# A change to a kernel

A Trainium2 kernel in Tile. Each change is traced through the code before it is run; then its result is given, and at the end why.

## The inputs

From the reference program:

~~~python
D_MODEL = 1024
BATCH = 1
SEQ = 256
DEPTH = 2
GRID_W = 64
CTX_LEN = 256
N_MIXERS = 2
N_LRU_LAYERS = (DEPTH + N_MIXERS - 1) // N_MIXERS
N_ATTN_LAYERS = DEPTH // N_MIXERS
D_RNN = D_MODEL
N_LRU_BLOCKS = 8
LRU_BLOCK = D_RNN // N_LRU_BLOCKS
CONV_W = 4
LRU_C = 8.0
HEAD_DIM = 64
N_HEADS = D_MODEL // HEAD_DIM
N_KV_HEADS = 4
KV_GROUP = N_HEADS // N_KV_HEADS
ROPE_THETA = 10000.0
Q_BLOCK = 128
N_EXPERTS = 16
N_EXPERT_GROUPS = 4
EXPERTS_PER_GROUP = N_EXPERTS // N_EXPERT_GROUPS
TOP_K = 2
EXPERT_FF = 512
N_MOD = 6
EPS = 1e-6
kernel_name = "hybrid_rglru_gqa_grouped_moe_dit"
~~~

The reference program's inputs, by name, type and shape:

~~~text
x: float32 [1, 256, 1024]
c: float32 [1, 1024]
ctx: float32 [1, 256, 1024]
c_ctx: float32 [1024]
ada_w: float32 [2, 1024, 6144]
ada_b: float32 [2, 6144]
norm_mix_w: float32 [2, 1024]
norm_ffn_w: float32 [2, 1024]
lru_in_w: float32 [1, 1024, 2048]
lru_conv_w: float32 [1, 4, 1024]
lru_conv_b: float32 [1, 1024]
lru_gate_a_w: float32 [1, 2, 8, 128, 128]
lru_gate_a_b: float32 [1, 2, 1024]
lru_gate_x_w: float32 [1, 2, 8, 128, 128]
lru_gate_x_b: float32 [1, 2, 1024]
lru_lambda: float32 [1, 2, 1024]
lru_out_w: float32 [1, 1024, 1024]
attn_qkv_w: float32 [1, 1024, 1536]
attn_q_norm_w: float32 [1, 64]
attn_k_norm_w: float32 [1, 64]
attn_o_w: float32 [1, 1024, 1024]
router_w: float32 [1024, 16]
router_b: float32 [16]
moe_w1: float32 [2, 16, 1024, 512]
moe_w3: float32 [2, 16, 1024, 512]
moe_w2: float32 [2, 16, 512, 1024]
~~~

## The kernel

This version passes the check below. Parts that the changes do not touch are left out, as marked.

~~~python
import itertools
from contextlib import ExitStack
import concourse.bass as bass
import concourse.tile as tile
from concourse import mybir
from concourse._compat import with_exitstack
F32 = mybir.dt.float32
F32R = mybir.dt.float32r
BF16 = mybir.dt.bfloat16
I32 = mybir.dt.int32
AF = mybir.ActivationFunctionType
ALU = mybir.AluOpType
AX = mybir.AxisListType
ET = mybir.EngineType
D = 1024
NK = 8
E = 16
FF = 512
# ... lines 19 to 21 left out
AHEAD = 4
FAR = 8192
LEAD = 4
QT = 8
NV = 5
EARLY = [[(0, 4), (0, 5)], [(0, 6), (0, 7)], [(0, 8), (0, 9)], [(1, 0), (1, 1)], [(1, 2), (1, 3)], [(1, 4), (1, 5)],
# ... lines 28 to 36 stand in the diff
C_J = 145
C_CG = 148
# ... lines 39 to 49 stand in the diff
                  lru_lambda, lru_out_w, attn_qkv_w, attn_q_norm_w, attn_k_norm_w, attn_o_w,
                  router_w, router_b, moe_w1, moe_w3, moe_w2, cf, out, dbg=None):
    nc = tc.nc
    PSUM = bass.MemoryType.PSUM
    cp = ctx.enter_context(tc.tile_pool(reuse_waits="tile", name="const", bufs=1))
    wp = ctx.enter_context(tc.tile_pool(reuse_waits="tile", name="weights", bufs=NW))
# ... lines 56 to 60 left out
    dp = ctx.enter_context(tc.tile_pool(reuse_waits="tile", name="dram", bufs=1, space=bass.MemoryType.DRAM))
    def bank(name="bank"):
        if "spare" in banks:
            return banks["spare"]()
        return banks["pool"].tile([128, 512], F32, tag="bank", name=name)
    def show(name, ap):
        if dbg is not None and name in dbg:
            nc.gpsimd.dma_start(dbg[name], ap)
    late = {}
# ... lines 70 to 76 stand in the diff
        jobs.append((key, parts))
    def send(pool=wp):
# ... lines 79 to 84 stand in the diff
        if key[0] in ("w1", "w2", "w3") and key[2] >= FIRST:
            i, k = key[1:]
            if (i, k) not in wanted:
                cnk, eok = counts[i]
                wanted[i, k] = (nc.values_load(cnk[0:1, k:k + 1], engines=[ET.SP], min_val=0, max_val=512),
                                nc.values_load(eok[0:1, k:k + 1], engines=[ET.SP], min_val=0, max_val=E - 1))
            kw["cond"] = wanted[i, k][0] > 0
            parts = [(0, 4096, parts(wanted[i, k][1]))]
        for lo, hi, src in parts:
            dst = t[:, lo:hi]
            nd = len(src.shape)
            if nd == 3:
                dst = dst.rearrange("p (a b) -> p a b", a=src.shape[1])
            if nd == 3:
                m = src.shape[1] // 2
                pieces = [(dst[:, :m], src[:, :m]), (dst[:, m:], src[:, m:])]
            for d1, s1 in pieces:
                ins = nc.sync.dma_start(d1, s1, **kw)
                if state.get("after") is not None and state["held"] < AHEAD:
                    state["held"] += 1
                    tc.add_manual_dep(ins.ins, state["after"].ins.name, mybir.DependencyInfo(
                        mybir.DependencyClass.Sync, mybir.DependencyReason.DATA), reason="reads before loads")
                if len(issued) >= AHEAD:
                    tc.add_manual_dep(ins.ins, issued[-AHEAD].ins.name, mybir.DependencyInfo(
                        mybir.DependencyClass.Sync, mybir.DependencyReason.DATA), reason="few loads in flight")
                issued.append(ins)
        live[key] = t, pool
    def take(key):
        return live[key][0]
    def done(key, more=True):
        pool = live.pop(key)[1]
        if more and (pool is not state.get("brief") or state["sent"] < LAST):
            send(pool)
    def mm3(pb, wh, wl, xh, xl, start, stop):
        nc.tensor.matmul(pb, wh, xh, start=start, stop=False, skip_group_check=True)
        nc.tensor.matmul(pb, wh, xl, start=False, stop=False, skip_group_check=True)
        nc.tensor.matmul(pb, wl, xh, start=False, stop=stop, skip_group_check=True)
    def ada_job(i, n):
        add_job(("ada", i, n), [(0, 4096, kview(ada_w[i], n * 512, n * 512 + 512))])
    for n in range(4):
        ada_job(0, n)
    iw = lru_in_w[0]
# ... lines 127 to 132 left out
                (2048, 4096, lru_gate_x_w[0].rearrange("d n p e -> p (d n) e")),
            ])
        for t in LATE[h]:
            ada_job(*t)
    for h in range(2):
        add_job(("out", h), [(0, 4096, kview(lru_out_w[0], h * 512, h * 512 + 512))])
    def moe_jobs(i):
        for e in range(E):
            for name, w, d in (("w1", moe_w1, 0), ("w3", moe_w3, 0), ("w2", moe_w2, 1)):
                for k in [e - d] + ([e] if d and e == E - 1 else []):
                    if 0 <= k < FIRST:
                        add_job((name, i, k), [(0, 4096, w[i, k].rearrange("(k p) f -> p k f", p=128))])
                    elif k >= FIRST:
                        add_job((name, i, k), lambda r, w=w: w[i, bass.ds(r, 1)].rearrange("o (k p) f -> p (o k) f", p=128))
    for t in sum(FILL[:2], []):
        ada_job(*t)
    moe_jobs(0)
    LAST = [key for key, _ in jobs].index(("w1", 0, E - 2))
# ... lines 151 to 157 left out
    cst = cp.tile([128, C_N], F32, name="cst")
    nc.scalar.dma_start(cst[:, 0:128], cf[:, 0:128])
    ident = cst[:, C_ID:C_ID + 128]
# ... lines 161 to 163 left out
    ip = init.enter_context(tc.tile_pool(reuse_waits="tile", name="init", bufs=1, side="right"))
# ... lines 165 to 170 left out
    for _ in range(NW):
        send()
    v1 = ip.tile([128, 128], F32, name="v1")
    v2 = ip.tile([128, 128], F32, name="v2")
    nc.gpsimd.memset(v2, 0.0)
    def rows(t, at, src):
        n = src.shape[0]
        nc.gpsimd.dma_start(t[at:at + n, :], src)
# ... lines 179 to 211 left out
    io_b = cp.tile([128, 256], BF16, name="io_b")
# ... lines 213 to 223 left out
        for dst, at in ((lt_b, C_LT), (io_b, C_IO), (dup_b, C_DUP)):
# ... lines 225 to 227 left out
    adx = ctx.enter_context(tc.tile_pool(reuse_waits="tile", name="adx", bufs=2))
    def ada_mm(i, n, more=True, ra=None):
        w = take(("ada", i, n)).rearrange("p (k f) -> p k f", k=NK)
        pa = bank()
# ... lines 232 to 260 left out
    def spread(dst, v, j, halves=range(2)):
# ... lines 262 to 311 left out
        pr = bank()
# ... lines 313 to 318 left out
    class Router:
        def __init__(self, i, chunks, pool):
            self.i, self.chunks, self.pool = i, chunks, pool
            C = len(chunks)
            self.conds = sorted({a // 2 for a in chunks})
            self.hr = dp.tile([128 * C, D], F32, name=f"hr{i}")
            self.yr = yr0 if i == 0 else out[0]
            self.lg = cp.tile([128, C, E], F32, name=f"lg{i}")
            self.gm, self.ab, self.bb = {}, {}, {}
            self.plain = len(self.conds) == 1
            for j in self.conds:
                self.gm[j] = pool.tile([128, D], F32, name=f"gm{j}", bufs=1)
                if self.plain:
                    continue
                self.ab[j] = pool.tile([128, D], F32, name=f"ab{j}", bufs=1)
                self.bb[j] = pool.tile([128, D], F32, name=f"bb{j}", bufs=1)
# ... lines 335 to 377 left out
        def turn(self, n, s):
            if s == 0:
                self.xT[n] = self.pool.tile([128, D], F32, tag="xT", name="xT", bufs=1)
            pb = bank()
            for k in range(4):
                kk = 4 * s + k
                nc.tensor.transpose(pb[:, k * 128:(k + 1) * 128], xr[:, self.chunks[n], kk * 128:(kk + 1) * 128], ident)
            if s == 0:
                nc.scalar.activation(self.xT[n][:, 0:512], pb, AF.Copy)
            else:
                nc.vector.tensor_copy(self.xT[n][:, 512:1024], pb)
        def scaled(self, dst, pb, s, vector=False):
# ... lines 390 to 403 left out
    def project_out(R, src, key, fill=()):
        C = len(R.chunks)
# ... lines 406 to 450 left out
    with tc.tile_pool(reuse_waits="tile", name="big0", bufs=1) as bp:
        hctx = ExitStack()
        hctx.enter_context(tc.manual_schedule(engines={ET.Pool}))
# ... lines 454 to 476 left out
        with tc.tile_pool(reuse_waits="tile", name="n0", bufs=2) as n0, \
# ... lines 478 to 493 left out
        with tc.tile_pool(reuse_waits="tile", name="m0", bufs=1) as mp:
# ... lines 495 to 583 left out
        with tc.tile_pool(reuse_waits="tile", name="o0", bufs=2) as op:
# ... lines 585 to 591 left out
    def moe(R, after=None):
        with ExitStack() as ctx2:
            if after is not None:
                state["brief"] = ctx2.enter_context(tc.tile_pool(reuse_waits="tile", name="weights0", bufs=1))
                send(state["brief"])
            moe_(R, ctx2.enter_context(tc.tile_pool(reuse_waits="tile", name=f"route{R.i}", bufs=1, side="right")),
# ... lines 598 to 603 left out
    def moe_(R, rp, early):
        i, chunks, conds, hr, yr, lg = R.i, R.chunks, R.conds, R.hr, R.yr, R.lg
        C = len(chunks)
        T = 128 * C
        NX = 3
        def places():
            xg = [rp.tile([128, D], F32, name=f"xg{a}") if i == 0 or a == 2 else xr[:, a, :] for a in range(NX)]
            xh = rp.tile([128, D], F32, name="xh")
            sx = [rp.tile([128, FF], F32, name=f"sx{a}") if i == 0 or a > 1 else None for a in range(4)]
            ys = [rp.tile([128, D], F32, name=f"y{a}") for a in range(3)] if i == 0 else [xr[:, 2 + a, :] for a in range(2)]
# ... lines 614 to 616 left out
        if i == 0:
            xg, xh, sx, ys = places()
        with tc.tile_pool(reuse_waits="tile", name=f"r{i}", bufs=1) as q:
# ... lines 620 to 636 left out
            def ranks(v, n, name):
# ... lines 638 to 640 left out
                gt = small([128, n, 4, 2, 4], name + "g")
# ... lines 642 to 673 left out
            cn = rp.tile([128, E], I32, name="cn")
# ... lines 675 to 679 left out
            nc.vector.tensor_copy(cn, pcn[:, 0:E])
            nc.vector.tensor_copy(cnf, pcn[:, 0:E])
            show(f"cn{i}", cn)
            gate = rp.tile([128, C, E], F32, name="gate")
            def values(lo, hi, gv):
                for s in range(3):
                    nc.vector.tensor_copy(V[:, :, lo:hi, 2 + s], gv[:, :, lo:hi])
                    if s < 2:
                        nc.vector.tensor_sub(gv[:, :, lo:hi], gv[:, :, lo:hi], V[:, :, lo:hi, 2 + s])
            def gates():
                nc.vector.tensor_reduce(mx, pm.rearrange("p (c e) -> p c e", c=C), AX.X, ALU.add)
                nc.vector.reciprocal(mx, mx)
                nc.vector.tensor_mul(gate, pm.rearrange("p (c e) -> p c e", c=C), mx.unsqueeze(2).to_broadcast([128, C, E]))
                values(0, FIRST, gate)
        if i == 1:
            R.gf = rp.tile([128, D], F32, name="gf")
            xg, xh, sx, ys = places()
        ps1v = ps1.rearrange("p (c e) -> p c e", c=C)
        work = ExitStack()
        wk = work.enter_context(tc.tile_pool(reuse_waits="tile", name=f"moe{i}", bufs=2))
        banks["ctx"].close()
        mp = work.enter_context(tc.tile_pool(reuse_waits="tile", name=f"psm{i}", bufs=2, space=PSUM))
# ... lines 702 to 756 stand in the diff
        def gather(dst, idx, rows=128):
            nc.gpsimd.indirect_dma_start(out=dst[0:rows, :], out_offset=None, in_=hr[:, :],
                                         in_offset=bass.IndirectOffsetOnAxis(ap=idx[0:rows, :], axis=0),
                                         bounds_check=T - 1, oob_is_err=False)
        def turn(src, act=True):
            for s in range(2):
                pb = mbank("tp", 2)
                for k in range(4):
                    kk = 4 * s + k
                    nc.tensor.transpose(pb[:, k * 128:(k + 1) * 128], src[:, kk * 128:(kk + 1) * 128], ident)
                dst = src[:, 512 * s:512 * s + 512]
                if R.plain:
                    R.scaled(dst, pb, s, s == 1)
                elif act:
                    nc.scalar.activation(dst, pb, AF.Copy)
                else:
                    nc.vector.tensor_copy(dst, pb)
        def up(b, hT, W1, W3, s):
            hT = hT.rearrange("p (k t) -> p k t", k=NK)
            p1, p3 = mbank("up", 2), mbank("up", 2)
            for pw, W in ((p1, W1), (p3, W3)):
                at = 0
                for v, t0, _ in BLOCKS[b][1]:
                    G, Tn, fg = 1 << v, 128 >> v, FF >> v
                    for k in range(NK):
                        for g in range(G):
                            nc.tensor.matmul(pw[g * Tn:(g + 1) * Tn, at:at + fg], hT[:, k, t0:t0 + Tn],
                                             W[:, k, g * fg:(g + 1) * fg], start=k == 0, stop=k == NK - 1,
                                             skip_group_check=True)
                    at += fg
            nc.scalar.activation(s[:, 0:at], p1[:, 0:at], AF.Silu)
            nc.vector.tensor_mul(s[:, 0:at], s[:, 0:at], p3[:, 0:at])
        def flip(b, s, tag="pa"):
            fg = sum(FF >> v for v, _, _ in BLOCKS[b][1])
            pa = mbank(tag, 1 if tag == "pa" else 2)
            for q in range(fg // 128):
                nc.tensor.transpose(pa[:, q * 128:(q + 1) * 128], s[:, q * 128:(q + 1) * 128], ident)
            for lo in range(0, fg, 256):
                nc.vector.tensor_copy(s[:, lo:min(fg, lo + 256)], pa[:, lo:min(fg, lo + 256)])
        def row(e, b, bk):
            return ys[(e + b) % 2] if i or b == 0 else ys[2]
        def down(bk, aT, W2, ls, b, e):
            y, yo, ao = row(e, b, bk), 0, 0
            for v, _, z in BLOCKS[bk][1]:
                G, Tn, nq, dg = 1 << v, 128 >> v, 4 >> v, D >> v
                order = sorted(range(4), key=lambda f: (f % nq, f))
                for h in range(2 if G == 1 else 1):
                    py = mbank("py", 2)
                    wd = min(dg, 512)
                    for at, f in enumerate(order):
                        g, q = divmod(f, nq)
                        for j in range(G):
                            nc.tensor.matmul(py[j * Tn:(j + 1) * Tn, 0:wd],
                                             aT[:, ao + q * 128 + g * Tn:ao + q * 128 + (g + 1) * Tn],
                                             W2[:, f, j * dg + h * 512:j * dg + h * 512 + wd],
                                             start=at == 0, stop=at == 3, skip_group_check=True)
                    dst, gate = y[:, yo + h * 512:yo + h * 512 + wd], ls.gt[:, z, b:b + 1]
                    if i == 1:
                        for j in range(G):
                            ps, at = slice(j * Tn, (j + 1) * Tn), j * dg + h * 512
                            nc.vector.scalar_tensor_tensor(dst[ps, :], py[ps, 0:wd], gate[ps, :], R.gf[ps, at:at + wd],
                                                           ALU.mult, ALU.mult)
                    elif h == 0:
                        nc.vector.tensor_scalar(dst, py[:, 0:wd], gate, None, ALU.mult)
                    else:
                        nc.scalar.activation(dst, py[:, 0:wd], AF.Copy, scale=gate)
                nc.gpsimd.indirect_dma_start(out=yr[:, :].rearrange("r (g f) -> (r g) f", g=G),
                                             out_offset=bass.IndirectOffsetOnAxis(ap=ls.yi[:, z, b:b + 1], axis=0),
# ... lines 825 to 847 stand in the diff
        tq = ys[1:3] if C == 4 else [ys[1][:, 512 * a:512 * a + 512] for a in range(2)]
# ... lines 849 to 861 stand in the diff
            pk = ys[0][:, 0:E * E].rearrange("p (k e) -> p k e", k=E)
            nc.vector.tensor_tensor(pk, key.unsqueeze(1).to_broadcast([128, E, E]),
                                    key.unsqueeze(2).to_broadcast([128, E, E]), ALU.is_gt)
            nc.vector.tensor_reduce(key, pk, AX.X, ALU.add)
            nc.vector.tensor_tensor(pk, key.unsqueeze(1).to_broadcast([128, E, E]),
                                    cst[:, C_RANK + 16 * i:C_RANK + 16 * i + 16].unsqueeze(2).to_broadcast([128, E, E]),
                                    ALU.is_equal)
            t = ys[1][:, 0:C * E * E].rearrange("p (c k e) -> p c k e", c=C, k=E)
            def placed(dst, src, eng=nc.vector):
                nn = src.shape[1]
                eng.tensor_mul(t[:, 0:nn], pk.unsqueeze(1).to_broadcast([128, nn, E, E]),
                               src.unsqueeze(2).to_broadcast([128, nn, E, E]))
                nc.vector.tensor_reduce(dst, t[:, 0:nn], AX.X, ALU.add)
            cnk = rp.tile([128, E], I32, name="cnk")
            eok = rp.tile([128, E], I32, name="eok")
            ck = rp.tile([128, 1, E], F32, name="ck")
            for d, src in ((cnk, cnf), (eok, cst[:, C_E:C_E + E])):
# ... lines 879 to 884 stand in the diff
                nc.gpsimd.tensor_mul(tv, pkq.unsqueeze(1).to_broadcast([128, C, E, E]),
                                     src.unsqueeze(2).to_broadcast([128, C, E, E]))
        def order_sums():
# ... lines 888 to 894 stand in the diff
            for k in range(n):
                nc.tensor.transpose(pb[:, (k % 4) * 128:(k % 4) * 128 + 128], ident, ident)
        def load_n(e):
            return nc.values_load((cn if e < FIRST else counts[i][0])[0:1, e:e + 1], engines=main, min_val=0, max_val=T)
        def beside():
            banks["spare"] = lambda: mbank("up", 2)
# ... lines 901 to 904 left out
            else:
                for a in range(2):
                    sx[a] = adx.tile([128, FF], F32, tag="ra", name=f"sx{a}")
                    nc.gpsimd.memset(sx[a], 0.0)
                yield from R.gains()
            banks.pop("spare")
        other = beside()
        work.enter_context(tc.manual_schedule(engines={ET.DVE, ET.Activation, ET.Pool, ET.SP}))
        warm = wk.tile([128, 1], F32, name="warm", bufs=1)
        busy(2)
        lists(0)
        info[0].collect(0, 2)
        busy(4)
        info[0].tokens()
        fetch(0)
        lists(1)
        info[1].collect(0, 2)
        gates()
        info[1].tokens()
        fetch(1)
        lists(2)
        next(other, None)
        busy(8)
        info[0].collect(2, NV)
        info[1].collect(2, NV)
        nc.gpsimd.memset(xh, 0.0)
        fetch_next(0)
        next(other, None)
        busy(4)
        n, nb = load_n(0), None
        turn(xg[0])
        nc.scalar.activation(warm, cnf[:, 0:1], AF.Silu)
        info[0].expand()
# ... lines 938 to 1041 stand in the diff
    def spare(name, dt=F32R):
        return wp.tile([128, 4096], dt, tag="w", name=name)
    def enter(yr):
        def pool(name, bufs=1):
            return actx.enter_context(tc.tile_pool(reuse_waits="tile", name=name, bufs=bufs))
        px = ctx.enter_context(tc.tile_pool(reuse_waits="tile", name="weights1", bufs=1))
        hlo = px.tile([128, 4096], F32R, tag="w", name="hlo1").rearrange("p (k t) -> p k t", k=NK)
# ... lines 1049 to 1053 left out
        def wide(name, dt=F32R):
            return spare(name, dt).rearrange("p (k f) -> p k f", k=NK)
# ... lines 1056 to 1058 left out
        gf = [misc[:, 2048 + 1024 * z:3072 + 1024 * z] for z in range(2)]
        n1 = ExitStack()
        yp = n1.enter_context(tc.tile_pool(reuse_waits="tile", name="n1", bufs=1))
        ys = [misc[:, 1024 * z:1024 * z + 1024] for z in range(2)] + [yp.tile([128, D], F32, name=f"y{z}") for z in (2, 3)]
        A, B = scale_vec(1, SC_M, 96, "am1"), vec(1, SH_M)
        def parts(key, hi, lo, k, low):
            w = take(key).rearrange("p (k f) -> p k f", k=NK)[:, k, :]
            nc.scalar.activation(hi[:, k, :], w, AF.Copy)
            low.tensor_sub(lo[:, k, :], w, hi[:, k, :])
        with tc.manual_schedule(engines={ET.PE, ET.Activation, ET.DVE, ET.Pool}):
# ... lines 1069 to 1097 left out
        def add(a):
            nc.vector.tensor_add(xr[:, a, :], xr[:, a, :], ys[a])
            junk = ap.tile([128, D], BF16, tag="rtmp", name="junk", bufs=1)
            ss[a] = ap.tile([128, 1], F32, tag="ss", name="ss", bufs=4)
            nc.scalar.activation(junk, xr[:, a, :], AF.Square, accum_out=ss[a])
            nc.scalar.activation(ss[a], ss[a], AF.Sqrt, bias=eps, scale=1.0 / D)
# ... lines 1104 to 1109 left out
        def turn(a):
            j, ts = a // 2, slice(a * 128, a * 128 + 128)
            pbs = [bank(), bank()]
            for h in range(2):
                for k in range(4):
                    nc.tensor.transpose(pbs[h][:, k * 128:(k + 1) * 128], ys[a][:, (4 * h + k) * 128:(4 * h + k + 1) * 128],
                                        ident)
            for h in range(2):
                m = yp.tile([128, 4, 128], F32, tag="m", name="m", bufs=2)
                for k in range(4):
                    kk = 4 * h + k
                    src = pbs[h][:, k * 128:(k + 1) * 128]
                    if h:
                        nc.scalar.activation(m[:, k, :], src, AF.Identity, bias=B[:, kk, j:j + 1], scale=A[:, kk, j:j + 1])
                    else:
                        nc.vector.tensor_scalar(m[:, k, :], src, A[:, kk, j:j + 1], B[:, kk, j:j + 1], ALU.mult, ALU.add)
                ks = slice(4 * h, 4 * h + 4)
                nc.vector.tensor_copy(hhi[:, ks, ts], m)
                (nc.vector, nc.gpsimd)[h].tensor_sub(hlo[:, ks, ts], m, hhi[:, ks, ts])
# ... lines 1129 to 1210 left out
        with tc.manual_schedule(engines={ET.PE, ET.Activation, ET.DVE, ET.Pool}):
# ... lines 1212 to 1276 left out
    class Heads:
        def __init__(self):
            self.qT, self.kT, self.kTl, self.vv, self.ap = (late[s] for s in ("qT", "kT", "kTl", "vv", "ap"))
            self.pT = spare("pT", F32).rearrange("p (z s t) -> p z s t", z=4, s=4)
            self.pe = spare("pe", F32).rearrange("p (z t) -> p z t", z=NK)
            self.pes, self.at = {}, 0
# ... lines 1283 to 1299 left out
        def flip(self, pr, u, n):
            pe = self.pes.pop((pr, u, n))
            tb = bank()
            for s in range(4):
                nc.tensor.transpose(tb[:, s * 128:(s + 1) * 128], pe[:, s * 128:(s + 1) * 128], ident)
            dst = self.pT[:, 2 * (pr % 2) + u, :, n * 128:(n + 1) * 128]
            if n == 0 and (u == 0 or pr > 3):
                nc.vector.tensor_copy(dst, tb.rearrange("p (s t) -> p s t", s=4))
            else:
                nc.scalar.activation(dst, tb.rearrange("p (s t) -> p s t", s=4), AF.Copy)
# ... lines 1310 to 1333 left out
        for _ in range(2):
# ... lines 1335 to 1337 left out
    for _ in range(WX):
        send(wx)
    with ExitStack() as _:
        with tc.tile_pool(reuse_waits="tile", name="o1", bufs=2) as op:
# ... lines 1342 to 1349 left out
def _constants():
# ... lines 1351 to 1356 left out
    for z, lane in enumerate((i % 64, i % 32, 64 + i % 32)):
        a[:, C_DUP + 128 * z:C_DUP + 128 * z + 128] = i[:, None] == lane[None, :]
# ... lines 1359 to 1361 left out
    for ax, pos in enumerate((t // 64, t % 64)):
        ang = pos.astype(np.float32)[:, None] * inv
        for n in range(2):
            co, si = np.cos(ang[n * 128:n * 128 + 128]), np.sin(ang[n * 128:n * 128 + 128])
            at = C_COS + n * 64 + ax * 32
            a[:, at:at + 16] = co
            a[:, at + 16:at + 32] = co
            at = C_SIN + n * 64 + ax * 32
            a[:, at:at + 16] = -si
            a[:, at + 16:at + 32] = si
    e = np.arange(4)
    a[:, C_LM:C_LM + 16] = (e[None, :] < e[:, None]).reshape(-1)
    a[:, C_P] = i
    for v in range(3):
        a[:, C_J + v] = FAR * (1 << v) + i // (128 >> v)
    x = np.arange(E)
    a[:, C_E:C_E + 16] = x
# ... lines 1379 to 1384 stand in the diff
        'lru_gate_a_w', 'lru_gate_a_b', 'lru_gate_x_w', 'lru_gate_x_b', 'lru_lambda', 'lru_out_w', 'attn_qkv_w',
        'attn_q_norm_w', 'attn_k_norm_w', 'attn_o_w', 'router_w', 'router_b', 'moe_w1', 'moe_w3', 'moe_w2']
_OUTS = [((1, 256, 1024), 'float32')]
def kernel(**inputs):
    import numpy as _np
# ... lines 1390 to 1395 left out
    for name in _INS + ['consts']:
        a = _constants() if name == 'consts' else _np.ascontiguousarray(inputs[name])
        arrays[f"in_{name}_dram"] = a
        args.append(nc.dram_tensor(f"in_{name}_dram", a.shape, _mybir.dt.from_np(a.dtype), kind="ExternalInput").ap())
    for i, (shape, dtype) in enumerate(_OUTS):
        dt = _mybir.dt.from_np(_np.dtype(dtype))
        args.append(nc.dram_tensor(f"out_{i}_dram", shape, dt, kind="ExternalOutput").ap())
# ... lines 1403 to 1407 left out
~~~

## The check

Each version is built for the chip and then run in the instruction-level simulator with its race detector on. The run must end, and the outputs must be finite and agree with the reference within bounds. A version can fail by a data race, a semaphore race, a deadlock, NaN or inf, wrong values, a read of memory that it has not written, or a refusal by the build. The simulator fills memory that was never written with NaN and refuses most reads of bytes that still belong to an earlier tile. Tile gives a tile its slot at its first write; tiles of one tag take their slots in the order in which the code first writes them, while other ready work may be reordered; a deadlock over slots is found when the kernel is built.

## Change 1, to the kernel above

~~~diff
--- before.py
+++ after.py
@@ -28,9 +28,11 @@
          [(0, 10), (0, 11)], []]
 LATE = [sum(EARLY[0:3], []), sum(EARLY[3:8], [])]
 FILL = [[(1, 6), (1, 7)], [(1, 8), (1, 9)], [(1, 10), (1, 11)]]
-FIRST = 4
+FIRST = 3
 ADA_AT = [32, 34]
-ORDERS = [[0, 11, 1, 10, 2, 9, 3, 8, 4, 7, 5, 6], [0, 6, 1, 7, 2, 8, 3, 9, 4, 10, 5, 11]]
+ORDERS = [[11, 0, 10, 1, 9, 2, 8, 3, 7, 4, 6, 5, 12], [2, 0, 3, 1, 4, 5, 6, 7, 8, 9, 10, 11, 12]]
+ROOM = [[192, 160, 128, 128, 96, 96, 64, 64, 64, 64, 64, 64, 32], [160, 160, 64, 64] + 9 * [32]]
+BASE, MORE = 64, 192
 C_ID = 0
 C_LM = 128
 C_P = 144
@@ -39,11 +41,20 @@
 C_E = 212
 C_KEY = 228
 C_RANK = 244
-C_N = 276
-C_LT, C_IO, C_DUP = 276, 404, 660
-C_COS, C_SIN = 1044, 1172
-C_ALL = 1300
+C_ROOM = 276
+C_N = 308
+C_LT, C_IO, C_DUP = 308, 436, 692
+C_COS, C_SIN = 1076, 1204
+C_ALL = 1332
 BLOCKS = {0: (128, [(0, 0, 0)]), 1: (64, [(1, 0, 1)]), 2: (32, [(2, 0, 2)]), 3: (96, [(1, 0, 1), (2, 64, 3)])}
+KIND = {128: 0, 64: 1, 32: 2, 96: 3}
+def room(i, k):
+    return MORE if k < FIRST else ROOM[i][ORDERS[i][k - FIRST]]
+def blocks(i, k):
+    if k < FIRST:
+        return [(KIND[BASE], 0)]
+    r = room(i, k)
+    return [(KIND[r], 0)] if r <= 128 else [(0, 0), (KIND[r - 128], 128)]
 @with_exitstack
 def hybrid_kernel(ctx: ExitStack, tc: tile.TileContext, x, c, ctxt, c_ctx, ada_w, ada_b, norm_mix_w, norm_ffn_w,
                   lru_in_w, lru_conv_w, lru_conv_b, lru_gate_a_w, lru_gate_a_b, lru_gate_x_w, lru_gate_x_b,
@@ -70,7 +81,7 @@
     jobs = []
     live = {}
     state = {"sent": 0, "held": 0}
-    counts, wanted, issued = {}, {}, []
+    counts, wanted, issued, owed = {}, {}, [], []
     def kview(w, n0, n1):
         return w[:, n0:n1].rearrange("(k p) f -> p k f", p=128)
     def add_job(key, parts):
@@ -79,6 +90,9 @@
         if state["sent"] >= len(jobs):
             return
         key, parts = jobs[state["sent"]]
+        if key[0] in ("w1", "w2", "w3") and key[2] >= FIRST and key[1] not in counts:
+            owed.append(pool)
+            return
         state["sent"] += 1
         t = pool.tile([128, 4096], F32, tag="w", name="w")
         kw = {}
@@ -702,55 +716,56 @@
         def mbank(tag, bufs):
             return mp.tile([128, 512], F32, tag=tag, name=tag, bufs=bufs)
         class Lists:
-            def __init__(self, e, b0, nb, pool, tag):
-                self.e, self.b0, self.nb, self.pool, self.tag = e, b0, nb, pool, tag
+            def __init__(self, e, bases, left=False):
+                self.e, self.bases, self.nb, self.left = e, bases, len(bases), left
             def match(self):
                 self.ohs = []
-                w, many = 128 * self.nb, 3 if C > 2 else 2
+                many = 3 if C > 2 else 2
+                self.at = [0] if self.left else self.bases
+                w = self.at[-1] + 128
                 for n in range(C):
-                    oh = wk.tile([128, w], BF16, tag=f"oh{self.tag}", name="oh", bufs=many * C if self.tag == "m" else C)
+                    oh = wk.tile([128, w], BF16, tag="oh", name="oh", bufs=many * C)
                     at = (ps1v if self.e < FIRST else psp)[:, n, self.e:self.e + 1]
-                    if self.b0 == 0:
+                    if not self.left:
                         nc.vector.tensor_scalar(oh[:, 0:w], io_b[:, 0:w], at, None, ALU.is_equal)
                     else:
-                        nc.vector.tensor_scalar(oh[:, 0:w], io_b[:, 0:w], 128.0 * self.b0, at, ALU.add, ALU.is_equal)
+                        nc.vector.tensor_scalar(oh[:, 0:w], io_b[:, 0:w], float(self.bases[0]), at, ALU.add, ALU.is_equal)
                     self.ohs.append(oh)
             def collect(self, lo=0, hi=NV):
                 if lo == 0:
-                    self.pr = mbank("ls", 1) if self.tag == "m" and self.e not in (1, 2) else mbank("py", 2)
+                    self.pr = mbank("ls", 1) if self.left or self.e not in (1, 2, 3) else mbank("py", 2)
                 w = self.nb * NV
-                for b in range(self.nb):
+                for b, at in enumerate(self.at):
                     for n in range(C):
-                        nc.tensor.matmul(self.pr[:, b * NV + lo:b * NV + hi], self.ohs[n][:, b * 128:(b + 1) * 128],
+                        nc.tensor.matmul(self.pr[:, b * NV + lo:b * NV + hi], self.ohs[n][:, at:at + 128],
                                          V[:, n, self.e, lo:hi], start=n == 0, stop=n == C - 1)
                 if hi == NV:
-                    self.r1 = wk.tile([128, w], BF16, tag=f"r1{self.tag}", name="r1", bufs=2)
+                    self.r1 = wk.tile([128, w], BF16, tag="r1", name="r1", bufs=2)
                     nc.vector.tensor_copy(self.r1, self.pr[:, 0:w])
             def tokens(self):
-                m, tag = self.nb, self.tag
+                m = self.nb
                 pr = self.pr[:, 0:m * NV].rearrange("p (e c) -> p e c", e=m)
-                f = wk.tile([128, m], F32, tag=f"ft{tag}", name="ft", bufs=1)
+                f = wk.tile([128, m], F32, tag="ft", name="ft", bufs=1)
                 nc.vector.tensor_reduce(f, pr[:, :, 0:2], AX.X, ALU.add)
-                self.gi = self.pool.tile([128, m], I32, tag=f"gi{tag}", name="gi", bufs=1 if tag == "x" else E)
+                self.gi = rp.tile([128, m], I32, tag="gi", name="gi", bufs=E)
                 nc.vector.tensor_scalar(self.gi, f, 1.0, cst[:, C_J:C_J + 1], ALU.mult, ALU.add)
             def expand(self):
-                m, w, tag = self.nb, self.nb * NV, self.tag
-                px = mbank("pa", 1) if self.e >= FIRST or tag == "x" else mbank("py", 2)
+                m, w = self.nb, self.nb * NV
+                px = mbank("pa", 1) if self.e >= FIRST or self.left else mbank("py", 2)
                 for v in range(3):
                     nc.tensor.matmul(px[:, v * w:(v + 1) * w], dup_b[:, v * 128:(v + 1) * 128], self.r1,
                                      start=True, stop=True)
-                self.r = r = wk.tile([128, 4, m, NV], F32, tag=f"r{tag}", name="r", bufs=1 if tag == "x" else 4)
+                self.r = r = wk.tile([128, 4, m, NV], F32, tag="r", name="r", bufs=4)
                 nc.vector.tensor_copy(r[:, 0].rearrange("p e c -> p (e c)"), self.r1)
                 nc.vector.tensor_copy(r[:, 1:4].rearrange("p v e c -> p (v e c)"), px[:, 0:3 * w])
             def index(self):
-                m, tag, r = self.nb, self.tag, self.r
-                bufs = 1 if tag == "x" else E
-                yi = self.pool.tile([128, 4, m], I32, tag=f"yi{tag}", name="yi", bufs=bufs)
-                f = wk.tile([128, 4, m], F32, tag=f"f{tag}", name="f", bufs=1)
+                m, r = self.nb, self.r
+                yi = rp.tile([128, 4, m], I32, tag="yi", name="yi", bufs=E)
+                f = wk.tile([128, 4, m], F32, tag="f", name="f", bufs=1)
                 nc.vector.tensor_add(f, r[:, :, :, 1], r[:, :, :, 0])
                 for z, v in enumerate((0, 1, 2, 2)):
                     nc.vector.tensor_scalar(yi[:, z], f[:, z], float(1 << v), cst[:, C_J + v:C_J + v + 1], ALU.mult, ALU.add)
-                gt = self.pool.tile([128, 4, m], F32, tag=f"gt{tag}", name="gt", bufs=bufs)
+                gt = rp.tile([128, 4, m], F32, tag="gt", name="gt", bufs=E)
                 nc.vector.tensor_add(gt, r[:, :, :, 4], r[:, :, :, 3])
                 nc.vector.tensor_add(gt, gt, r[:, :, :, 2])
                 self.yi, self.gt = yi, gt
@@ -825,23 +840,8 @@
                                              in_=y[:, yo:yo + dg], in_offset=None, bounds_check=T * G - 1,
                                              oob_is_err=False, compute_op=ALU.add)
                 yo, ao = yo + dg, ao + nq * 128
-        def pick(n, base, fn, none=None):
-            with tc.If(n > base + 64) as c0:
-                with tc.If(n > base + 96) as c1:
-                    fn(0)
-                with c1.Else():
-                    fn(3)
-            with c0.Else():
-                with tc.If(n > base + 32) as c1:
-                    fn(1)
-                with c1.Else():
-                    with tc.If(n > base) as c2:
-                        fn(2)
-                    if none is not None:
-                        with c2.Else():
-                            none()
         main = [ET.PE, ET.Activation, ET.DVE, ET.Pool]
-        info, npool = {}, {}
+        info, spent = {}, []
         psp = rp.tile([128, C, E], F32, name="psp")
         gp = rp.tile([128, C, E], F32, name="gp")
         pkq = ys[0][:, 0:E * E].rearrange("p (k e) -> p k e", k=E)
@@ -849,13 +849,18 @@
         def fetch(e):
             if R.plain and e > 1:
                 nc.gpsimd.memset(xg[e % NX], 0.0)
-            npool[e] = nc.values_load((cn if e < FIRST else counts[i][0])[0:1, e:e + 1], engines=[ET.Pool], min_val=0, max_val=T)
-            pick(npool[e], 0, lambda v: gather(xg[e % NX], info[e].gi[:, 0:1], BLOCKS[v][0]))
+            gather(xg[e % NX], info[e].gi[:, 0:1], BLOCKS[blocks(i, e)[0][0]][0])
         def fetch_next(e):
-            with tc.If(npool[e] > 128):
+            def rows(n):
                 if R.plain:
                     nc.gpsimd.memset(xh, 0.0)
-                gather(xh, info[e].gi[:, 1:2])
+                gather(xh, info[e].gi[:, 1:2], n)
+            if e < FIRST:
+                n = nc.values_load(cn[0:1, e:e + 1], engines=[ET.Pool], min_val=0, max_val=T)
+                with tc.If(n > BASE):
+                    rows(128)
+            elif len(blocks(i, e)) > 1:
+                rows(BLOCKS[blocks(i, e)[1][0]][0])
         def order():
             key = rp.tile([128, E], F32, name="key")
             nc.vector.scalar_tensor_tensor(key, cnf, 16.0, cst[:, C_KEY:C_KEY + E], ALU.mult, ALU.add)
@@ -879,6 +884,17 @@
                 placed(ck, src.unsqueeze(1))
                 nc.vector.tensor_copy(d, ck[:, 0])
             counts[i] = cnk, eok
+            spent[:] = key, ck
+            for pool in [owed.pop(0) for _ in owed[:]]:
+                send(pool)
+        def order_over():
+            t = spent[0]
+            nc.vector.tensor_sub(t, counts[i][0], cst[:, C_ROOM + 16 * i:C_ROOM + 16 * i + 16])
+            o = spent[1][:, 0, 0:1]
+            nc.vector.tensor_reduce(o, t, AX.X, ALU.max)
+            over = rp.tile([128, 1], I32, name="overi")
+            nc.vector.tensor_scalar(over, o, 0.0, None, ALU.max)
+            return over
         def order_rest():
             for at, src in zip(tq, (ps1v, gate)):
                 tv = at.rearrange("p (c k e) -> p c k e", c=C, k=E)
@@ -888,7 +904,8 @@
             for at, dst in zip(tq, (psp, gp)):
                 nc.vector.tensor_reduce(dst, at.rearrange("p (c k e) -> p c k e", c=C, k=E), AX.X, ALU.add)
         def lists(e):
-            info[e] = Lists(e, 0, 2, rp, "m")
+            bases = [0, BASE] if e < FIRST else [at for _, at in blocks(i, e)]
+            info[e] = Lists(e, bases)
             info[e].match()
         def busy(n):
             pb = mbank("tp", 2)
@@ -938,104 +955,132 @@
         info[2].collect()
         info[2].tokens()
         fetch(2)
-        lists(3)
         next(other, None)
         order()
         order_rest()
         def weights(e, *names):
             return [take((w, i, e)).rearrange("p (k f) -> p k f", k=4 if w == "w2" else NK) for w in names]
-        def rest(b, e, n, W1, W3):
-            with tc.If(n > 128 * b):
-                W2, = weights(e, "w2")
-                one = Lists(e, b, 1, wk, "x")
-                one.match()
-                one.collect()
-                one.tokens()
-                one.expand()
-                one.index()
-                gather(xh, one.gi[:, 0:1])
-                turn(xh)
-                up(0, xh, W1, W3, sr)
-                flip(0, sr, "py")
-                down(0, sr, W2, one, 0, 3 * e + 2)
-                if b + 1 < C:
-                    rest(b + 1, e, n, W1, W3)
-        sr = wk.tile([128, FF], F32, name="sr", bufs=1) if C > 2 else None
-        def ups(e, n, n1):
+        def ups(e, n):
             W1, W3 = weights(e, "w1", "w3")
-            def ahead():
-                if e + 1 < E:
-                    turn(xg[(e + 1) % NX])
-            def first(v):
-                up(v, xg[e % NX], W1, W3, sx[e % 2])
-                ahead()
-                if v == 0:
-                    with tc.If(n > 128):
-                        turn(xh)
-                        pick(n, 128, lambda v1: up(v1, xh, W1, W3, sx[2 + e % 2]))
-                        if C > 2:
-                            rest(2, e, n, W1, W3)
-            def none():
-                with tc.If(n1 > 0):
-                    ahead()
-            pick(n, 0, first, none if n1 is not None else None)
+            for (kind, at), src, dst in zip(blocks(i, e), (xg[e % NX], xh), (sx[e % 2], sx[2 + e % 2])):
+                up(kind, src, W1, W3, dst)
+            if e < FIRST:
+                with tc.If(n > BASE):
+                    turn(xh)
+                    up(0, xh, W1, W3, sx[2 + e % 2])
+                    flip(0, sx[2 + e % 2], "py")
+            if e + 1 < E:
+                turn(xg[(e + 1) % NX])
+        def flips(e):
+            for b, (kind, at) in enumerate(blocks(i, e)):
+                flip(kind, sx[2 * b + e % 2], ("pa", "py")[b])
         def downs(e, n):
             W2, = weights(e, "w2")
-            def more(v):
-                flip(v, sx[2 + e % 2], "py")
-                down(v, sx[2 + e % 2], W2, info[e], 1, e)
-            def second(v):
-                down(v, sx[e % 2], W2, info[e], 0, e)
-                if v == 0:
-                    with tc.If(n > 128):
-                        pick(n, 128, more)
-            pick(n, 0, second)
+            for b, (kind, at) in enumerate(blocks(i, e)):
+                down(kind, sx[2 * b + e % 2], W2, info[e], b, e)
+            if e < FIRST:
+                with tc.If(n > BASE):
+                    down(0, sx[2 + e % 2], W2, info[e], 1, e)
         for e in range(E + 1):
             n1 = None
             if e < E:
-                if e + 1 < E:
+                if e + 1 < FIRST:
                     n1 = load_n(e + 1)
-                ups(e, n, n1)
+                ups(e, n)
                 if e == 0:
                     info[1].expand()
-                    info[3].collect()
-                    info[3].tokens()
                     info[2].expand()
                     order_sums()
                 if e + 2 < E:
                     done(("w1", i, e))
                     done(("w3", i, e))
                 if e == 1:
+                    info[3].collect()
+                    info[3].tokens()
                     info[3].expand()
                     info[4].collect()
-                if e + 3 < E:
-                    if e > 0:
-                        info[e + 3].tokens()
-                        info[e + 3].expand()
-                        info[e + 3].index()
-                    if e == 1:
-                        info[2].index()
-                        info[3].index()
+                    info[2].index()
+                    info[3].index()
+                if e > 0 and e + 3 < E:
+                    info[e + 3].tokens()
+                    info[e + 3].expand()
+                    info[e + 3].index()
                 if e + 1 < E:
                     fetch_next(e + 1)
-                if e + 3 < E:
+                if e == 1:
+                    fetch(3)
+                if e > 0 and e + 3 < E:
                     fetch(e + 3)
             if e > 0:
                 downs(e - 1, nb)
                 if e + 1 < E:
                     done(("w2", i, e - 1))
             if e < E:
-                flip(0, sx[e % 2])
+                flips(e)
                 if e == 0:
                     info[0].index()
                     info[1].index()
                     values(FIRST, E, gp)
+                    lists(3)
                     lists(4)
+                    over = order_over()
                 elif e + 4 < E:
                     info[e + 4].collect()
                 if e + 5 < E:
                     lists(e + 5)
+                if FIRST <= e + 1 < E and len(blocks(i, e + 1)) > 1:
+                    turn(xh)
             n, nb = n1, n
+        def leftover():
+            sr, wr = sx[0], xg[0]
+            def expert(w, k):
+                return w[i, k] if k < FIRST else w[i, bass.ds(eid, 1)].rearrange("o r f -> (o r) f")
+            def block(k, nk, at):
+                with tc.If(nk > at):
+                    one = Lists(k, [at], True)
+                    one.match()
+                    one.collect()
+                    one.tokens()
+                    one.expand()
+                    one.index()
+                    nc.gpsimd.memset(xh, 0.0)
+                    gather(xh, one.gi[:, 0:1])
+                    turn(xh)
+                    hT = xh.rearrange("p (k t) -> p k t", k=NK)
+                    p1, p3 = mbank("up", 2), mbank("up", 2)
+                    for kk in range(NK):
+                        for z, w in enumerate((moe_w1, moe_w3)):
+                            nc.gpsimd.dma_start(wr[:, z * FF:z * FF + FF], expert(w, k)[kk * 128:(kk + 1) * 128, :])
+                        for z, pw in enumerate((p1, p3)):
+                            nc.tensor.matmul(pw, hT[:, kk, :], wr[:, z * FF:z * FF + FF], start=kk == 0, stop=kk == NK - 1)
+                    nc.scalar.activation(sr, p1, AF.Silu)
+                    nc.vector.tensor_mul(sr, sr, p3)
+                    flip(0, sr, "pa")
+                    y, py = ys[0], [mbank("py", 2) for _ in range(2)]
+                    for f in range(4):
+                        nc.gpsimd.dma_start(wr, expert(moe_w2, k)[f * 128:(f + 1) * 128, :])
+                        for h in range(2):
+                            nc.tensor.matmul(py[h], sr[:, f * 128:(f + 1) * 128], wr[:, h * 512:h * 512 + 512],
+                                             start=f == 0, stop=f == 3)
+                    for h in range(2):
+                        hs = slice(h * 512, h * 512 + 512)
+                        if i == 1:
+                            nc.vector.scalar_tensor_tensor(y[:, hs], py[h], one.gt[:, 0, 0:1], R.gf[:, hs], ALU.mult, ALU.mult)
+                        else:
+                            nc.vector.tensor_scalar(y[:, hs], py[h], one.gt[:, 0, 0:1], None, ALU.mult)
+                    nc.gpsimd.indirect_dma_start(out=yr[:, :], out_offset=bass.IndirectOffsetOnAxis(ap=one.yi[:, 0, 0:1], axis=0),
+                                                 in_=y, in_offset=None, bounds_check=T - 1, oob_is_err=False,
+                                                 compute_op=ALU.add)
+                    if at + 128 < T:
+                        block(k, nk, at + 128)
+            most = nc.values_load(over[0:1, 0:1], engines=main, min_val=0, max_val=T)
+            with tc.If(most > 0):
+                for k in range(E):
+                    nk = load_n(k)
+                    if k >= FIRST:
+                        eid = nc.values_load(counts[i][1][0:1, k:k + 1], engines=[ET.Pool], min_val=0, max_val=E - 1)
+                    block(k, nk, room(i, k))
+        leftover()
         work.close()
         open_banks(f"psum{i + 1}")
     actx = ExitStack()
@@ -1379,6 +1424,7 @@
     a[:, C_KEY:C_KEY + 16] = np.where(x < FIRST, 65536 + 16384 * (FIRST - 1 - x), E - 1 - x)
     for i in range(2):
         a[:, C_RANK + 16 * i:C_RANK + 16 * i + 16] = list(range(FIRST)) + [FIRST + r for r in ORDERS[i]]
+        a[:, C_ROOM + 16 * i:C_ROOM + 16 * i + 16] = [room(i, k) for k in range(E)]
     a[:, C_CG:C_CG + 64] = np.repeat(128 * np.arange(4) - FAR, 16)
     return a
 _INS = ['x', 'c', 'ctx', 'c_ctx', 'ada_w', 'ada_b', 'norm_mix_w', 'norm_ffn_w', 'lru_in_w', 'lru_conv_w', 'lru_conv_b',
~~~

### Trace

1. Hunks in order.
- Constants: `FIRST` 4 to 3, `ORDERS` 13 entries, new `ROOM`, `BASE, MORE = 64, 192`; `C_ROOM = 276`, later columns shift by 32; `KIND`, `room`, `blocks`.
- `owed` list; `send` defers w1/w2/w3 jobs with `key[2] >= FIRST` until `counts[i]` exists.
- `Lists`: `bases`, `left`; tags `oh`, `r1`, `ft`, `gi`, `r`, `yi`, `f`, `gt` lose their suffix; `pr` in "py" for e in 1, 2, 3.
- `pick` removed; `fetch`, `fetch_next` static except `e < FIRST`.
- `order` sends owed jobs; `order_over` writes `over`.
- `ups`, `flips`, `downs` static by `blocks`; `lists(3)` and `info[3]` calls move; `turn(xh)` after `flips`.
- `leftover` under `tc.If(most > 0)`; `C_ROOM` filled.

2. Constants. `range(3)` plus 13 entries gives 16 ranks; both `ORDERS` rows are permutations of 0..12; both `ROOM` rows have 13 entries. 276+32=308, 308+128=436, +256=692, +384=1076, 1204, 1332. Layer 0 rooms for k=3..15: 64,192,64,160,64,128,64,128,64,96,64,96,32. Layer 1: 64,160,64,160, then 32 nine times (k=3 takes rank 2: 64; k=7 takes rank 4: 32). Every size maps in `KIND` (192-128=64, 160-128=32). The widest `oh` is 256 columns, equal to `io_b`.

3. `send` and `live`. At the time of `order()` no MoE `done` has been traced, so the slots hold the first MoE jobs in order w1 0, w3 0, w1 1, w3 1, w2 0, w1 2, w3 2, w2 1, then w1 3. The ninth job now needs `counts`; where `send` reaches it before `order()`, it is parked in `owed` and sent inside `order()`, before `ups(0)`. `take(("w1",i,3))` comes at e=3, after several `done` calls. The value of `NW` is left out. No missing key follows from the printed lines.

4. "py" slots (bufs 2) in the preamble. `info[0]` uses "ls", `info[1]` py#1. `info[0].expand()` takes py#2; `info[2].collect()` takes py#3, which needs py#1 free: its readers, `tokens` and the `r1` copy, are traced earlier. In the loop: `flip(..., "py")` inside the If of `ups(0)` takes py#4, `info[1].expand` py#5, `info[2].expand` py#6, each with readers right behind. At e=1 `info[3].collect()` takes a py tile, read by the `r1` copy and `info[3].tokens()` on the next line. No tile outlives two later allocations.

5. "ls" (bufs 1). At e=1 `info[4].collect()` is followed by `info[4].tokens()` in the same trip; then `elif e + 4 < E` gives `info[5].collect()`, whose `tokens` run at e=2 before `info[6].collect()`. Last: e=11 collects 15, e=12 reads it. One slot is enough.

6. `oh` (bufs `many*C`). Layer 1: C=2, 4 slots, two lists live. `lists(2)` is traced before `info[0].collect(2, NV)` in both versions, so it waits on list 0's release by PE matmuls that need `V` from `gates()`, traced earlier on DVE. At e=0 `lists(3)`, `lists(4)`, `lists(5)` follow each other. `lists(5)` needs list 3's slots, released by `info[3].collect()` at e=1. In the passing code list 3 was consumed at e=0, so only 4 and 5 were live; now three are live with room for two. Layer 0: C=4, 12 slots, three lists fit.

7. Is that a deadlock in layer 1? DVE is under `manual_schedule`, so the suspicion is that DVE stands at `lists(5)`'s first `tensor_scalar` until PE runs `info[3].collect()`. What precedes that on PE? At e=1: `ups(1, n)`, with `up` matmuls, the block `tc.If(n > BASE)`, and `turn(xg[2])`. PE is not in this region's manual set; if no enclosing region orders it, `info[3].collect()` may be moved ahead when ready. It needs `oh` of list 3 (written before `lists(5)`), `V[:, :, 3:]` from `values(FIRST, E, gp)` (before `lists(3)`), and a py slot; py#5 and py#6 are released by DVE copies of e=0. All are earlier on DVE. The preamble case of step 6 has the same shape, but here an If stands in the way.

8. The If. `ups(1)` contains `with tc.If(n > BASE)` since 1 < FIRST. An If block is scheduled as one unit and instructions outside are not interleaved with it. Trace order is: `lists(5)` (end of e=0), `up` of e=1, the If, `turn`, `info[3].collect()`. `lists(5)` lies in the straight code before the If, the releasing matmuls of list 3 lie after it. The If needs DVE (`tensor_mul` in `up`, the copies in `flip`, `R.scaled`), and DVE's written order puts `lists(5)` first. So `lists(5)` waits for an `oh` slot, the slot waits for `info[3].collect()`, and that sits behind an If which DVE reaches only after `lists(5)`. In the preamble the Ifs between `lists(2)` and `collect(2, NV)` do not exist: `fetch_next(0)` is traced after both collects. That explains why the passing code fits with 4 slots.

9. Count check for layer 1. C=2 follows from `tq = ... if C == 4 else` two halves of 512 = 2·16·16 and `T - 1` bounds on a 256-row `out[0]`. `many = 3 if C > 2 else 2` gives `bufs = 4`. Live at the end of e=0: list 3 (2 tiles), list 4 (2 tiles, read at e=1 `info[4].collect()`), list 5 (2 more). Six tiles, four slots, and neither holder is read before the If of `ups(1)`. Steady state: at the end of e≥1, `info[e+4].collect()` precedes `lists(e+5)`, so only the first trip overflows.

10. Remaining places, briefly.
- `r` (bufs 4): r0, r1, r2 by e=0; r0 and r1 released by `index` at the end of e=0; r3 at e=1 fits.
- `sx`: `flips(e)` now covers only written columns; for e < FIRST `sx[2 + e % 2]` is flipped inside the If that writes it and read under the same condition `nb > BASE`.
- `xh`: `fetch_next(e+1)` follows `ups(e)`; `turn(xh)` at the end of the trip precedes `ups(e+1)`. `xh` is memset before first use; skipped gather rows keep finite data.
- `xg`: `turn` reads 128 rows where a gather wrote 64; zeroing for layer 0 is in lines left out.
- `order_over`: `tensor_sub` with int32 `cnk` and fp32 `cst` on DVE; `key` and `ck` are reused after their last reads in `order`.
- `leftover`: `gi`, `yi`, `gt` with `bufs=E` are all released by then; PSUM tags are the existing ones, 2+2+2+1+1 = 8 banks. Bases 0 and 64 cover positions 0..191 = `MORE` without overlap.

11. Weighing. The one fault that follows from printed lines is the `oh` shortage in layer 1 at the first trip: six live tiles in four slots with an If unit between the allocation and the release. A slot deadlock is found at build, ahead of any run-time fault. It fails to occur only if the scheduler may move `info[3].collect()` ahead of the If or `lists(5)` behind it; the manual order on DVE speaks against the latter. The forecast is a deadlock reported by the build.

Verdict before the run: it deadlocks (chance of passing: 17 in 100).

### Result

The version deadlocked.

~~~text
DeadlockException: Deadlock detected!
Tile oh_13787 (needed by I-13788, InstTensorScalarPtr from kernel.py::730) is waiting for a slot of tag 'oh' (without tag= or offset=, a tile's tag is its name) of pool 'moe1' (bufs=4); all of that tag's slots are held by oh_13775, oh_13777, oh_13779, oh_13781.
Tile w_13904 (needed by I-13905, InstDMACopy from kernel.py::116) is waiting for a slot of tag 'w' (without tag= or offset=, a tile's tag is its name) of pool 'weights' (bufs=7); all of that tag's slots are held by w_13066, w_13102, w_13123, w_13126, w_13548, w_13571, w_13708.
If the tiles on a line above must be live at the same time, raise bufs= for their tag or give some of them another tag.
  line 1449, in kernel: with _tile.TileContext(nc) as tc:
~~~

## Trying a fix

Steps 8 and 9 found it: `oh_13787` of pool `moe1` is list 5's first tile, the four holders are lists 3 and 4. `w_13904` likely only waits behind it. List 3 must be read before the If of `ups(1)`; collecting it at e=0 needs no slots.

~~~diff
--- before.py
+++ after.py
@@ -996,6 +996,4 @@
                     done(("w3", i, e))
                 if e == 1:
-                    info[3].collect()
-                    info[3].tokens()
                     info[3].expand()
                     info[4].collect()
@@ -1023,4 +1021,6 @@
                     values(FIRST, E, gp)
                     lists(3)
+                    info[3].collect()
+                    info[3].tokens()
                     lists(4)
                     over = order_over()
~~~

List 3's matmuls now precede `lists(5)` and the If, so lists 4 and 5 fill the four slots. The "py" tile is read at once, `r1` holds one of two slots, and no space is added. Hidden risks remain: experts with `k >= FIRST` now run unconditionally although their loads keep `kw["cond"]`, so a zero count would leave weights unwritten; `leftover` is also untried. A pass is somewhat more likely than not. Chance of passing: 62 in 100.

The patched version read memory that it had not written, or went out of bounds.

~~~text
RuntimeError: Attempt to read data for sbuf tensor w_15335 (id: 1436) accessed memory that's potentially conflicting with
  - w_14685 (line 97, id: 1393)
~~~

### A second try, on top of the first

The run shows that the slot deadlock is gone: the build finished, and a fault it hid now shows at run time. The message says that a read through `w_15335` meets bytes of the earlier `w_14685`, so the later tile's load did not write them. For `key[2] >= FIRST`, `send` sets `kw["cond"] = wanted[i, k][0] > 0`, which skips the load of an expert with count 0. The old `ups` and `downs` skipped the same expert through `pick(n, 0, ...)`. Change 1 made them static, so `up` and `down` read w1, w3 and w2 whatever the count. With the static reads kept, the repair must write every such tile. Restoring the Ifs would undo the static blocks; dropping the condition on the load, common to all three names, keeps them. The index `wanted[i, k][1]` stays a valid expert number.

~~~diff
--- before.py
+++ after.py
@@ -103,5 +103,4 @@
                 wanted[i, k] = (nc.values_load(cnk[0:1, k:k + 1], engines=[ET.SP], min_val=0, max_val=512),
                                 nc.values_load(eok[0:1, k:k + 1], engines=[ET.SP], min_val=0, max_val=E - 1))
-            kw["cond"] = wanted[i, k][0] > 0
             parts = [(0, 4096, parts(wanted[i, k][1]))]
         for lo, hi, src in parts:
~~~

Every weight tile is now loaded before the unconditional matmuls read it, for empty experts too. Their list rows are zero, so `gi` and `yi` start at `FAR`, beyond the bounds check, and the finite product is dropped. No tile or slot is added; the count register merely goes unused. The remaining risks are the stale or unwritten rows of `xg` under an all-skipped gather, whose zeroing is partly left out, and the `leftover` block. A pass is likely. Chance of passing: 80 in 100.

The patched version passed the check.

The run confirms that both messages are gone; it was not run on a chip. The patch cures both faults for the check: list 3 releases its slots before `lists(5)`, and each weight tile is written. It gives up the skipped loads of empty experts. The rows that an empty expert computes are dropped by the bounds check with or without the load, so the skipped load itself could not change the outputs; what the check refused is the read. Moving `lists(5)` behind the collects of e = 1 would be another cure for the first fault. "List 3 must be read before the If" is false: more `oh` slots would also do. "needs no slots" is false: `mbank("py", 2)` takes one of two. The condition's removal was not run alone.

## Why change 1 failed

The rule for the slots comes from the first message and the code: a tile of a full tag waits until a holder's readers finish, and tiles of one tag are first written in code order, so the collect at e = 1 cannot write its `py` tile before the `flip` inside the `tc.If` has written its own. Before the change `info[3].collect()` ran at e = 0, so only lists 4 and 5 were live; layer 0 has 12 slots, so three lists fit there.

The rule for the second fault comes from the check: it refuses most reads of bytes that still belong to an earlier tile. A load under `kw["cond"]` writes its tile only when the condition holds, so its readers must run only where that condition held, or the bytes must be written in some other way, as by a load that always runs. Before the change `pick(n, 0, ...)` kept the matmuls of an empty expert from running.

On a chip. The build stops while the instructions are being ordered, so no program exists and nothing reaches a chip.

The trace in hindsight. Step 6 counted three live lists against room for two, and step 9 six `oh` tiles against four slots; step 8 closed the cycle through the If of `ups(1)`. The first message bears out the counts of four holders and one waiting tile; it does not name the If, and that part of the cycle follows from the code.

Step 7 is false in "All are earlier on DVE". The `flip(..., "py")` inside that If takes py#7, so the collect takes py#8. Tiles of one tag are first written in code order, and py#7 needs a `tensor_mul` that follows `lists(5)`. This also settles step 11's doubt about moving the collect ahead.

Step 3 rested on the left-out `NW`; the message gives pool `weights` 7 slots. Step 10's `xg` zeroing rested on left-out lines.

The trace named no second fault, and the first patched version showed one. Step 11 is therefore false in "The one fault that follows from printed lines": the condition in `send` and the unconditional reads are both printed. Step 3 followed the keys of the loads and step 10 the rows of `xg`, `xh` and `sx`, but neither set the condition in `send` against the new unconditional reads of the weights. The forecast of the first try named that risk.

To carry over. When a change moves the producer or the last reader of a tagged tile across loop trips, count that tag's live tiles against `bufs` on the first trip, for every value `bufs` takes. Where they exceed it, check whether the releasing reader can run only after work that the waiting, manually ordered engine has still to do, be it in a `tc.If` or for an earlier tile of a tag that the reader's own output uses. When a change removes a condition from readers, look for the same condition on the loads that fill what they read.
